# A change to a kernel

A Trainium2 kernel in raw Bass. Each change is traced through the code before it is run; then its result is given, and at the end why.

## The inputs

From the reference program:

~~~python
D_MODEL = 2048
BATCH = 1
SEQ = 256
DEPTH = 1
HEAD_DIM = 128
N_HEADS_DIFF = 6
N_HEADS_MOBA = 4
N_HEADS_DIL = 6
N_SELF_HEADS = N_HEADS_DIFF + N_HEADS_MOBA + N_HEADS_DIL
W_DIFF = N_HEADS_DIFF * HEAD_DIM
W_MOBA = N_HEADS_MOBA * HEAD_DIM
W_DIL = N_HEADS_DIL * HEAD_DIM
MIX_WIDTH = W_DIFF + W_MOBA + W_DIL
DIFF_QK_DIM = HEAD_DIM // 2
Q_BLOCK = 128
MOBA_BLOCK = 256
MOBA_TOPK = 3
MOBA_Q_CHUNK = 64
DIL_PAIRS = ((128, 1), (512, 4), (2048, 16))
DIL_BLOCK = 128
N_BUCKETS = 32
REL_MAX_DIST = 2048
N_MEM = 256
N_MEM_HEADS = 4
MEM_WIDTH = N_MEM_HEADS * HEAD_DIM
D_FF = 5632
CONV_WIDTH = 3
NORM_EPS = 1e-6
NEG_INF = -1e30
MIX_WIDTH_2 = D_MODEL
NSA_HEADS = 8
NSA_KV_HEADS = 2
HEAD_DIM_2 = MIX_WIDTH_2 // 2 // NSA_HEADS
NSA_WIDTH = NSA_HEADS * HEAD_DIM_2
GQA_GROUP = NSA_HEADS // NSA_KV_HEADS
KV_WIDTH = NSA_KV_HEADS * HEAD_DIM_2
ROPE_DIM = HEAD_DIM_2 // 4
ROPE_THETA = 500000.0
CMP_LEN = 32
CMP_STRIDE = 16
CMP_HIDDEN = 2 * HEAD_DIM_2
SEL_LEN = 64
def setup_inputs(seed=0):
    out = dict(first_inputs(seed))
    for name, value in second_inputs(seed + 1).items():
        if name != "x":
            out[name + "_2"] = value
    return out
def setup_inputs(seed=0):
    import zlib
    import numpy as np
    out = dict(_drawn_inputs(seed))
    spreads = {}
    factors = {'g_mix': 2.874,
     'diff_subln': 4.049,
     'g_cross': 8.0,
     'g_mem': 8.0,
     'g_ffn': 3.803,
     'conv_b': 8.0,
     'ff1_pre_g_2': 4.503,
     'ff1_post_g_2': 6.37,
     'mix_pre_g_2': 3.498,
     'mix_post_g_2': 13.6,
     'cmp_pos_k_2': 8.0,
     'nsa_gate_b_2': 50.085,
     'conv_b_2': 3.144,
     'rg_b_a_2': 54.164,
     'rg_b_i_2': 40.398,
     'attn_out_g_2': 27.918,
     'rec_out_g_2': 27.885,
     'ff2_pre_g_2': 22.925,
     'ff2_post_g_2': 37.391,
     'ple_pre_g_2': 34.612,
     'ple_post_g_2': 25.516,
     'cmp_pos_v_2': 6.571}
    for name, (base, spread) in spreads.items():
        noise = np.random.default_rng([zlib.crc32(name.encode()), seed]).standard_normal(out[name].shape)
        drawn = base * np.exp(spread * noise) if base else spread * noise
        out[name] = __import__('jax').numpy.asarray(drawn.astype(out[name].dtype))
    for name, factor in factors.items():
        out[name] = (out[name] * factor).astype(out[name].dtype)
    return out
~~~

## The kernel

This version passes the check below. Parts that the changes do not touch are left out, as marked.

~~~python
import math
from contextlib import ExitStack
import numpy as np
import concourse.bass as bass
from concourse import mybir
F32 = mybir.dt.float32
F32R = mybir.dt.float32r
I32 = mybir.dt.int32
ALU = mybir.AluOpType
ACT = mybir.ActivationFunctionType
AX_X = mybir.AxisListType.X
P = 128
T = 256
D = 2048
DC = D // P
FF = 5632
FC = FF // P
NB = 512
SLOTS = 4
# ... lines 20 to 22 left out
SCALE = 128 ** -0.5
DIFF_SCALE = 64 ** -0.5
# ... lines 25 to 32 left out
VEC_AT = {}
# ... lines 34 to 43 left out
PH = {}
_u = _c = 0
for _name, _cbs, _upc in PHASES:
    PH[_name] = dict(name=_name, u0=_u, c0=_c, cbs=_cbs, upc=_upc)
# ... lines 48 to 50 left out
LATE_AT = [8, 9, 10, 11, 5, 6, 7]
# ... lines 52 to 55 left out
HEADS = [0, 1, 2, 3, 4, 5, 10, 11, 12, 13, 14, 15, 6, 7, 8, 9]
START = [1, 5, 9, 13, 17, 21, 41, 43, 46, 48, 51, 53, 57, 59, 62, 64]
LAG = [3 if h < 6 else 2 for h in HEADS]
OUT_AT = [h if h < 6 else ([42, 43, 6, 7][h - 6] if h < 10 else 36 + h - 10) for h in range(16)]
# ... lines 60 to 66 left out
def stage_units():
    late = [("w", e, 512 * cb, u) for e, cb in ((1, 3), (2, 4), (3, 1)) for u in range(8)]
# ... lines 69 to 72 left out
    late, cmp = iter(late), iter(cmp)
# ... lines 74 to 78 left out
PAIRED = ["up", "ff1_up", "ff2_up", "ple_gate"]
# ... lines 80 to 82 left out
assert all(STAGE[k][0] in "wg" and (STAGE[k][0] == "g" or STAGE[k][1] == e) for k, e in STAGE_END.items())
TURNS_OF_ROPE = {15: (0, 8, 6), 17: (1, 0, 7), 19: (2, 2, 6), 23: (3, 12, 7), 36: (4, 16, 6), 53: (5, 4, 7), 56: (6, 6, 7)}
NSTART = [50, 54, 58, 62, 66, 70, 74, 78]
CONV0 = {58: (0, 1), 59: (2, 3), 66: (4, 5), 67: (6, 7)}
# ... lines 87 to 93 stand in the diff
    cst = np.zeros((P, NCST), np.float32)
    cst[:, CST_IDENT:CST_IDENT + P] = np.eye(P)
    q = np.arange(P)[:, None]
    k = np.arange(P)[None, :]
# ... lines 98 to 108 left out
    half = np.arange(16, dtype=np.float32)
# ... lines 110 to 116 left out
    add = np.tile(np.where(dist >= 0, 0.0, NEG), (16, 1))
# ... lines 118 to 121 left out
class Chain:
    def __init__(self, eng, sem):
        self.eng, self.sem, self.n, self.reg = eng, sem, 0, 0
    def tick(self, ins):
        ins.then_inc(self.sem, 1)
# ... lines 127 to 133 left out
        self.first, self.per, self.reg = self.n, per, i * per
# ... lines 135 to 137 left out
def run_blocks(eng, ph, block, chain=None, per=0, peel=0):
# ... lines 139 to 153 left out
def program(nc, a, out):
    with ExitStack() as ctx:
        base = 16512
        at = {}
# ... lines 158 to 169 left out
        WHL = sb("WHL", "wh", [P, 2, SLOTS, 1024], F32R)
        wh, wl = WHL[:, 0, :, :], WHL[:, 1, :, :]
        X = sb("X", "x", [P, DC, T])
        OPR = sb("OPR", "op", [P, DC, 2, T], F32R)
        OPF = sb("OPF", "op", [P, 8192])
        HR = sb("HR", "h", [P, FC, 2, T], F32R)
        HF = sb("HF", "h", [P, FC * 512])
        HFc = HF[:, :].rearrange("p (c t) -> p c t", t=T)
        vec = sb("vec", "vec", [P, NVEC])
        T1 = sb("T1", "t1", [P, 4, T])
        T2 = sb("T2", "t2", [P, 4, T])
        S = sb("S", "s", [P, 2688])
        RSTD = sb("RSTD", "rstd", [P, T])
        RSTDM = sb("RSTDM", "rstd_mem", [P, T])
        ident = sb("ident", "ident", [P, P])
        ones = sb("ones", "ones", [P, P])
        SM = sb("SM", "sm", [P, 64])
        acc = ctx.enter_context(nc.psum_tensor("acc", [P, 8, 512], F32))
        rtab_dram = nc.dram_tensor("rtab", [16, 512], F32)
        def sem(name):
            return ctx.enter_context(nc.semaphore(name))
        raw_part = [sem(f"raw_part{i}") for i in range(SLOTS)]
        raw_full = [sem(f"raw_full{i}") for i in range(SLOTS)]
        hi_done, lo_done, units_used = sem("hi_done"), sem("lo_done"), sem("units_used")
        t1_full, acc_free = sem("t1_full"), sem("acc_free")
        xs_hi, xs_lo = sem("xs_hi"), sem("xs_lo")
# ... lines 196 to 200 left out
        colsum_ready, stat_ready = sem("colsum_ready"), sem("stat_ready")
        sq_done, sq_added = sem("sq_done"), sem("sq_added")
        var_ready, rstd_ready = sem("var_ready"), sem("rstd_ready")
        root_ready, row_ready = sem("root_ready"), sem("row_ready")
# ... lines 205 to 207 left out
        half_c = sem("half_c")
        half_mm = sem("half_mm")
        half_t1, half_y, post_sq, first_x = sem("half_t1"), sem("half_y"), sem("post_sq"), sem("first_x")
# ... lines 211 to 226 left out
        p_out = sem("p_out")
# ... lines 228 to 237 left out
        n_tp, n_pt, n_o, n_of = sem("n_tp"), sem("n_pt"), sem("n_o"), sem("n_of")
        r_c0, r_xc, r_hi, r_lo = sem("r_c0"), sem("r_xc"), sem("r_hi"), sem("r_lo")
        head_sq = sem("head_sq")
        r_ev, r_sig, r_h, y_done = sem("r_ev"), sem("r_sig"), sem("r_h"), sem("y_done")
# ... lines 242 to 248 stand in the diff
        def bank_of(g):
            return 4 * ((g + 1) % 2) if g < PH["in_c"]["c0"] else 4 * (g % 2)
        def t1_count(g):
            return g + 1 - (0 if g < 3 else 13 if g < 18 else 14 if g < 76 else 31)
        def stat_bank(ph):
            return bank_of(ph["c0"] + (1 if ph["name"] in PAIRED + ["ple_gb"] else 0)) + 3
# ... lines 255 to 269 left out
        def post_bank(name):
            return 7 if name == "mix_post" else (bank_of(last_of(PH[UNDER[name]])) + 4) % 8 + 3
        def row_of(name):
            return acc[:, post_bank(name), T:2 * T]
        ROOT, RECIP = SM[:, 58:60], SM[:, 62:64]
        def proj_bank(c):
            last = bank_of(last_of(PH["ff2_down"]))
# ... lines 277 to 282 stand in the diff
        NORMS = ["mix", "mem", "cross", "ffn", "final", "ff1_pre", "ff1_post", "mix_pre",
                 "attn", "rec", "mix_post", "ff2_pre", "ff2_post", "ple_pre", "ple_post"]
        N = {n: i for i, n in enumerate(NORMS)}
        PRE = {n: i for i, n in enumerate(["mix", "cross", "ffn", "ff1_pre", "mix_pre", "ff2_pre", "ple_pre"])}
        POOLED = {n: i for i, n in enumerate(n for n in NORMS if n not in PRE and n not in ("attn", "rec"))}
        OPS = [("mix", 16), ("attn1", 13), ("mem", 16), ("cross", 16), ("catt", 4), ("ffn", 16),
               ("ff1", 16), ("mixp", 16), ("nsa", 16), ("ff2", 16), ("p", 1), ("ple", 16), ("pl", 1)]
        FIRST_X = {n: i for i, n in enumerate(["mix_pre", "ff2_pre", "ple_pre"])}
        GG = SM[:, 0:16]
        POSTS = {n: i for i, n in enumerate(["final", "ff1_post", "mix_post", "ff2_post", "ple_post"])}
# ... lines 293 to 297 left out
        XS = {}
# ... lines 299 to 321 left out
        NMX, SUM, RZ = 0, 16, 32
# ... lines 323 to 350 left out
        WIN = T2f[:, 0:960]
# ... lines 352 to 362 left out
        LA = HFc[:, ZX:ZX + 8, :]
        IX = HF[:, CBR + 1616:CBR + 3664].rearrange("p (c t) -> p c t", t=T)
        A_ = OPF[:, 0:2048].rearrange("p (c t) -> p c t", t=T)
        SPC = [8, 16, 24, 32, 48]
        NSUM = [16, 40]
# ... lines 368 to 370 left out
        def _(sp):
# ... lines 372 to 413 left out
            for s in range(56):
                col, r = NB * LATE_AT[s // 8] - 256, s % 8
# ... lines 416 to 428 left out
            for n in range(16):
                u, col = n // 2, 0 if n % 2 else 1024
                load(PH["in_c"]["u0"] + n, 0,
                     a["w_in_2"][256 * u:256 * u + 256, col:col + NB].rearrange("(k p) n -> p k n", p=P))
            for s, unit in enumerate(STAGE):
                if s < 8:
                    continue
                if unit[0] == "w":
                    _, _, col, u = unit
# ... lines 438 to 459 left out
            for n, (first, last) in enumerate(OUT_GROUPS):
                sp.wait_ge(out_done, n + 1)
                sp.dma_start(out.rearrange("(c p) t -> p c t", p=P)[:, first:last, :], X[:, first:last, :])\
                  .then_inc(out_stored, 16)
            sp.wait_ge(out_stored, 16 * len(OUT_GROUPS))
        @block.tensor
        def _(pe):
            def stat(name, src, bank=7, wait=True):
                pe.wait_ge(colsum_ready, N[name] + 1)
                pe.wait_ge(ones_set, 3)
                pe.matmul(acc[:, bank, 0:T], ones[:, :], src, start=True, stop=True).then_inc(stat_ready, 1)
                if wait:
                    pe.wait_ge(var_ready, N[name] + 1)
            colsum = S[:, 1024:1280]
            def keep_busy(name, n):
                x = T1R[:, 0:2, :] if name == "mix_post" else OPR[:, 0, :, :] if name == "ple_post" else HR[:, 0, :, :]
                for _ in range(n):
                    pe.matmul(acc[:, post_bank(name) - 3, :], x[:, 0, 0:P], x, start=True, stop=True)
# ... lines 478 to 491 stand in the diff
                                   start=first and h == 0, stop=last, skip_group_check=True)
                return mm
            def spread(name):
                pe.wait_ge(root_ready, POSTS[name])
                for h in range(2):
                    mm = pe.matmul(row_of(name)[:, P * h:P * h + P], RECIP[:, h:h + 1].to_broadcast([P, P]), ident[:, :],
                                   start=h == 0, stop=True, skip_group_check=True)
                mm.then_inc(row_ready, 1)
            def post_stat(name):
                pe.wait_ge(colsum_ready, N[name] + 1)
                pe.wait_ge(acc_free, last_of(PH[UNDER[name]]))
                token_sums(name, colsum, True, False)
# ... lines 504 to 511 stand in the diff
                    for k in range(2):
                        pe.wait_ge(post_sq, 3 * POSTS[name] + (2 + k if h else 1))
                        at = 512 * h + T * k
# ... lines 515 to 538 stand in the diff
                pe.matmul(acc[:, stat_bank(ph), 0:T], ones[:, :], colsum, start=True, stop=True).then_inc(stat_ready, 1)
            def v_products(s, u, b):
                for k in range(2):
                    x = OPR[:, 2 * u + k, :, :]
                    w_hi, w_lo = wh[:, s, k * NB:(k + 1) * NB], wl[:, s, k * NB:(k + 1) * NB]
                    for t in range(2):
                        hi, lo = x[:, 0, t * P:(t + 1) * P], x[:, 1, t * P:(t + 1) * P]
                        pe.matmul(acc[:, b + t, :], hi, w_hi, start=u == 0 and k == 0, stop=False)
                        pe.matmul(acc[:, b + t, :], hi, w_lo, start=False, stop=False)
                        mm = pe.matmul(acc[:, b + t, :], lo, w_hi, start=False, stop=u == 7 and k == 1)
                return mm
            def gemm(name, opr, ready, tiles=4, norm=None, after=None, cross=False, half=None, post=False):
# ... lines 551 to 553 left out
                late = 0 if name == "ple_gb" else 2 if name in PAIRED else 1
                def block(c, i):
                    paired = name in PAIRED and isinstance(i, int) and c == 0
                    if name in PAIRED and isinstance(i, int) and c == 1:
                        return
                    g = ph["c0"] + c
                    if g == 1:
# ... lines 561 to 567 stand in the diff
                        b = bank_of(g + blk)
                        n = ph["u0"] + c * ph["upc"] + v
                        s = n % SLOTS
                        behind_final = name == "ff1_up" and paired and v == 2
                        if paired and v == (2 if name == "ff1_up" else 1):
                            pe.wait_ge(acc_free, g)
                        if behind_final:
                            pe.wait_ge(final_sum, 1)
                            pe.wait_ge(ones_set, 3)
                            pe.matmul(acc[:, b + 3, 0:T], ones[:, :], colsum, start=True, stop=True).then_inc(stat_ready, 1)
                        if name == "ple_gate" and v < 2:
                            pe.wait_ge(p_out, 3 if v else 1)
                        singly = half is not None and v == 0 and c == 0 and isinstance(i, int)
                        if not singly:
                            ready(u)
# ... lines 583 to 588 stand in the diff
                            last = u == ph["upc"] - 1 and k == chunks - 1
                            first = u == 0 and k == 0
                            for t in some:
                                col = k * width + t * P
                                if behind_final and first and t == 3:
                                    pe.wait_ge(var_ready, N["final"] + 1)
                                if t % 2 == 0 or first:
                                    pe.matmul(acc[:, b + t, :], wh[:, s, col:col + P], x,
# ... lines 597 to 603 left out
                        if post and c == ph["cbs"] - 1 and u == ph["upc"] - 1:
                            chunk(0, (0, 1))
                            chunk(1, (0, 1)).then_inc(half_mm, 1)
                            chunk(0, (2, 3))
                            mm = chunk(1, (2, 3))
                        else:
                            for k in range(chunks):
                                if singly:
                                    pe.wait_ge(xs_lo, half + k + 1)
                                mm = chunk(k, range(tiles))
                        mm.then_inc(units_used, 1)
                        if g == 1 and u == 5:
                            pe.wait_ge(cst_loaded, 16)
                            pe.wait_ge(rstd_ready, N["mix"] + 1)
# ... lines 618 to 639 left out
            def unit(n, g, ks, first, last, post=False):
                s = n % SLOTS
                pe.wait_ge(lo_done, n + 1)
                def chunk(k, some):
                    for t in some:
                        col = k * NB + t * P
                        dst, w_hi, w_lo = shared_tile(g, t), wh[:, s, col:col + P], wl[:, s, col:col + P]
                        pe.matmul(dst, w_hi, ks[k][:, 0, :], start=first and k == 0 and t % 2 == 0, stop=False,
                                  skip_group_check=True)
                        pe.matmul(dst, w_hi, ks[k][:, 1, :], start=False, stop=False, skip_group_check=True)
                        mm = pe.matmul(dst, w_lo, ks[k][:, 0, :], start=False, stop=last and k == 1,
                                       skip_group_check=True)
# ... lines 652 to 661 left out
            def scores(p):
# ... lines 663 to 668 left out
                for m in maps_of[p]:
                    if m >= 2:
                        pe.wait_ge(a_sb, m if p >= 6 else m - 1)
                    lo, hi = (64 * maps[m][1], 64 * maps[m][1] + 64) if h < 6 else (0, P)
# ... lines 673 to 963 left out
            for s, item in enumerate(STAGE):
# ... lines 965 to 967 left out
                if item[0] == "w":
                    _, e, _, u = item
                    first, last = u == (4 if e == 8 else 0), u == (3 if e == 8 else 7)
# ... lines 971 to 999 left out
            for n in range(16):
# ... lines 1001 to 1003 left out
                pe.wait_ge(xs_lo, XS["nsa"] + 2 * u + 2)
                unit(PH["wo_a"]["u0"] + n, PH["wo_a"]["c0"] + c, [OPR[:, 8 + 2 * u + k, :, :] for k in range(2)],
                     u == 0, u == 3)
                if n == 3:
                    stat("attn", colsum, wait=False)
            for n in range(16):
# ... lines 1010 to 1012 left out
                pe.wait_ge(xs_lo, XS["nsa"] + 8 + 2 * u + 2)
                unit(PH["wo_r"]["u0"] + n, PH["wo_r"]["c0"] + c, [OPR[:, 2 * u + k, :, :] for k in range(2)],
                     u == 0, u == 3, post=n == 15)
                if n == 2:
                    pe.wait_ge(var_ready, N["attn"] + 1)
                    stat("rec", colsum, wait=False)
            pe.wait_ge(var_ready, N["rec"] + 1)
            post_stat("mix_post")
# ... lines 1021 to 1031 stand in the diff
            act.dma_start(SM[0:24, 56:57], a["gate_b"]).then_inc(gb_loaded, 16)
            act.dma_start(ident[:, :], a["cst"][:, 0:P]).then_inc(cst_loaded, 16)
            act.dma_start(HF[0:32, 0:16], a["table"]).then_inc(tab_loaded, 16)
            act.dma_start(HF[0:32, 512:1024], a["onehot"]).then_inc(tab_loaded, 16)
# ... lines 1036 to 1038 left out
            def split(u, i, upc=0):
                s = u % SLOTS
                act.wait_ge(raw_full[s], i * (2 * upc * 16 // SLOTS) + 16 * (u // SLOTS + 1))
                if u >= SLOTS:
                    act.wait_ge(units_used, i * (2 * upc) + (u - SLOTS + 1))
                if 32 <= u < 40:
                    act.wait_ge(raw_part[s], 16 * ((u - 32) // SLOTS + 1))
                act.activation(wh[:, s, :], raw[:, s, :], ACT.Copy).then_inc(hi_done, 1)
            def splits(ph, c, i, first=0, end=None):
                for u in range(first, ph["upc"] if end is None else end):
                    n = ph["u0"] + c * ph["upc"] + u + LEAD
                    if n < UNITS:
                        split(n, i, ph["upc"])
                    if ph["name"] == "down" and c >= 1 and 8 <= u < 12:
                        operand_hi(4 * (c - 1) + u - 8)
            def operand_hi(k):
# ... lines 1055 to 1058 left out
                act.activation(OPR[:, k, 0, :], X[:, k, :], ACT.Copy, scale=GG[:, k:k + 1]).then_inc(xs_hi, 1)
            def take(ph, c, i, tiles=4, used=None):
                g = ph["c0"] + c
                if used is None:
                    act.wait_ge(units_used, i * (2 * ph["upc"]) + (ph["u0"] + (c + 1) * ph["upc"]))
                else:
                    act.wait_ge(units_used, used)
                if g >= 1:
                    act.wait_ge(acc_free, i * 2 + g)
                b = bank_of(g)
                act.activation(T1[:, 0:tiles, :], acc[:, b:b + tiles, T:2 * T], ACT.Copy).then_inc(t1_full, 1)
            def take_two(ph):
                u0 = ph["u0"]
                split(u0 + 16, 0)
                split(u0 + 17, 0)
                take(ph, 0, 0, used=u0 + 15)
                split(u0 + 18, 0)
                take(ph, 1, 0)
                split(u0 + 19, 0)
# ... lines 1078 to 1081 left out
            def take_halves(ph, name):
                g = last_of(ph)
                b = bank_of(g)
                act.wait_ge(acc_free, g)
                act.wait_ge(half_mm, POSTS[name] + 1)
                act.activation(T1[:, 0:2, :], acc[:, b:b + 2, T:2 * T], ACT.Copy).then_inc(half_t1, 1)
                act.wait_ge(units_used, ph["u0"] + ph["cbs"] * ph["upc"])
                act.activation(T1[:, 2:4, :], acc[:, b + 2:b + 4, T:2 * T], ACT.Copy).then_inc(t1_full, 1)
            def post_squares(name):
                src, done, count = last_quarter(name)
                act.wait_ge(colsum_ready, N[name] + 1)
                for h in range(2):
                    if h == 0:
                        act.wait_ge(half_y, POSTS[name] + 1)
                    else:
                        act.wait_ge(done, count)
                        for c in (2, 3):
                            act.activation(S[:, T * c:T * c + T], src[:, c, :], ACT.Square).then_inc(post_sq, 1)
                        return
                    act.activation(S[:, 512 * h:512 * (h + 1)], src[:, 2 * h:2 * h + 2, :].rearrange("p c t -> p (c t)"),
                                   ACT.Square).then_inc(post_sq, 1)
            def gemm(name, after=lambda c, i: None, tiles=4, norm=None, post=None):
                ph = PH[name]
                def block(c, i):
                    first = norm and isinstance(i, int) and c == 0
                    if name in PAIRED and c < 2:
                        if c == 0:
                            take_pair(ph, norm)
                            after(0, 0)
                            after(1, 0)
                        return
                    if name == "w_in" and c >= 3:
                        splits(ph, c, i)
                        return
                    if post and c == 3:
                        splits(ph, c, i, 0, ph["upc"] - 2)
                        act.activation(SM[:, 57:58], SM[:, 60:61], ACT.Sqrt)
                        splits(ph, c, i, ph["upc"] - 2, ph["upc"] - 1)
                        take_halves(ph, post)
                        post_squares(post)
                        return
                    if not first:
                        splits(ph, c, i, 1 if norm and isinstance(i, int) and c == (2 if name in PAIRED else 1) else 0)
                    take(ph, c, i, tiles)
                    if first:
                        split(ph["u0"] + ph["upc"] + LEAD, 0)
                        std(norm, bank=stat_bank(ph))
                    after(c, i)
                run_blocks(act, ph, block, peel=2 if post else 1 if norm else 0)
            def std(name, width=D, bank=7, factor=1.0):
                act.wait_ge(stat_ready, N[name] + 1)
                act.wait_ge(ones_set, 3)
                act.activation(S[:, 2304:2304 + T], acc[:, bank, 0:T], ACT.Sqrt, scale=1.0 / (width * factor * factor),
                               bias=SM[:, 60:61] if factor == 1.0 else SM[:, 61:62]).then_inc(var_ready, 1)
            def post_std(name, factor=1.0):
                act.wait_ge(stat_ready, N[name] + 1)
                act.wait_ge(ones_set, 3)
                act.activation(ROOT, acc[:, post_bank(name), 0:T:P], ACT.Sqrt, scale=1.0 / (D * factor * factor),
                               bias=SM[:, 60:61] if factor == 1.0 else SM[:, 61:62]).then_inc(var_ready, 1)
# ... lines 1141 to 1437 left out
            for s in range(8, 84):
# ... lines 1439 to 1463 left out
                if s == 49:
                    act.wait_ge(gb_loaded, 16)
                    act.wait_ge(acc_free, g0 + 5)
                    act.activation(HFc[0:24, ZG, :], HFc[0:24, ZG, :], ACT.Sigmoid,
                                   bias=SM[0:24, 56:57]).then_inc(gt_sig, 1)
# ... lines 1469 to 1474 left out
                if s in CONV0:
                    act.wait_ge(acc_free, g0 + (6 if s < 60 else 7))
                    for k in CONV0[s]:
                        act.activation(XC[:, k, :], HFc[:, ZX + k, :], ACT.Identity,
                                       scale=v("conv_w_2", 24 + k), bias=v("conv_b_2", k)).then_inc(r_c0, 1)
# ... lines 1480 to 1498 left out
            for n in range(16):
# ... lines 1500 to 1513 left out
                if n == 6:
                    act.wait_ge(r_a, 2)
                    act.activation(LA, LA, ACT.Exp, scale=2.0).then_inc(r_a, 1)
                if n == 7:
                    act.wait_ge(r_w, 1)
                    act.activation(XC, LA, ACT.Sqrt).then_inc(r_sw, 1)
# ... lines 1520 to 1535 left out
            def early_p(c, i):
                if c == 0:
                    act.dma_start(PF, a["p"].rearrange("(c p) t -> p c t", p=P)).then_inc(p_loaded, 16)
                if c == 1:
                    act.wait_ge(p_loaded, 16)
                    act.activation(OPR[:, P_OP:P_OP + 2, 0, :], PF, ACT.Copy).then_inc(xs_hi, 1)
            gemm("ff2_down", early_p, post="ff2_post")
            act.dma_start(HF[:, 12288:12800].rearrange("p (c t) -> p c t", t=T),
                          a["p"].rearrange("(c p) t -> p c t", p=P)).then_inc(p_loaded, 16)
            split(PH["ple_gate"]["u0"], 0)
            post_std("ff2_post", 0.5)
            proj_copy(0)
            prep(lambda c: X[:, c, :], "ple_pre_g_2", lambda c: OPR[:, c, 0, :], "ple_pre", PH["ple_gate"], "ple_pre")
            act.wait_ge(p_loaded, 32)
# ... lines 1550 to 1587 stand in the diff
            def bc(ap2, n):
                return ap2.rearrange("p (x t) -> p x t", x=1).to_broadcast([ap2.shape[0], n, T])
            def split(u, i, upc=0):
                s = u % SLOTS
                dve.wait_ge(hi_done, i * (2 * upc) + (u + 1))
                dve.tensor_tensor(wl[:, s, :], raw[:, s, :], wh[:, s, :].bitcast(F32), ALU.subtract)\
                   .then_inc(lo_done, 1)
            def splits(ph, c, i, first=0, end=None):
                for u in range(first, ph["upc"] if end is None else end):
                    n = ph["u0"] + c * ph["upc"] + u + LEAD
                    if n < UNITS:
                        split(n, i, ph["upc"])
                    if ph["name"] == "down" and c >= 1 and 8 <= u < 12:
                        operand_lo(4 * (c - 1) + u - 8)
            def operand_lo(k):
                if k == 0:
                    dve.wait_ge(gg_ready, 1)
                dve.wait_ge(xs_hi, XS["ff1"] + k + 1)
                dve.scalar_tensor_tensor(OPR[:, k, 1, :], X[:, k, :], GG[:, k:k + 1], OPR[:, k, 0, :].bitcast(F32),
                                         ALU.mult, ALU.subtract).then_inc(xs_lo, 1)
            def collect(ph, c, i, dst, tiles=4):
                g = ph["c0"] + c
                dve.wait_ge(t1_full, i * 2 + t1_count(g))
                b = bank_of(g)
                dve.tensor_tensor(dst, acc[:, b:b + tiles, 0:T], T1[:, 0:tiles, :], ALU.add).then_inc(acc_free, 1)
            def collect_half(ph, name, h, dst, done):
                g = last_of(ph)
                b = bank_of(g) + 2 * h
                if h == 0:
                    dve.wait_ge(half_t1, HALF_T1[name])
                else:
                    dve.wait_ge(t1_full, t1_count(g))
                dve.tensor_tensor(dst, acc[:, b:b + 2, 0:T], T1[:, 2 * h:2 * h + 2, :], ALU.add).then_inc(done, 1)
            def early_fold(name):
                dve.wait_ge(ssq_done, POOLED[name] + 1)
                chain(dve.tensor_tensor(S[:, 2048:2560], S[:, 0:512], S[:, 512:1024], ALU.add))
                dve.tensor_tensor(S[:, 1024:1280], S[:, 2048:2304], S[:, 2304:2560], ALU.add)\
                   .then_inc(colsum_ready, 1)
            def collected(ph, c, i):
                dve.wait_ge(acc_free, i * 2 + (ph["c0"] + c + 1))
            def v_rows(g, used, b, at):
# ... lines 1629 to 1631 left out
                for t in range(2):
                    ins = dve.tensor_scalar(HFc[:, 4 * at:4 * at + 4, P * t:P * t + P],
# ... lines 1634 to 1636 left out
            def gemm(name, evac, norm=None, post=None):
                ph = PH[name]
                def block(c, i):
# ... lines 1640 to 1644 left out
                    else:
# ... lines 1646 to 1654 left out
                        elif post and c == 3:
                            last = ph["upc"] - 1
# ... lines 1657 to 1660 left out
                        else:
                            late = 2 if name in PAIRED else 1
# ... lines 1663 to 1672 left out
            def collect_two(ph, dst):
                u0 = ph["u0"]
                split(u0 + 16, 0)
                split(u0 + 17, 0)
                collect(ph, 0, 0, dst[0])
                split(u0 + 18, 0)
                collect(ph, 1, 0, dst[1])
                split(u0 + 19, 0)
# ... lines 1681 to 1733 left out
            def rstd(name, dst=RSTD):
                n = N[name]
                dve.wait_ge(var_ready, n + 1)
                dve.reciprocal(dst[:, :], S[:, 2304:2304 + T]).then_inc(rstd_ready, 1)
                dve.wait_ge(rstd_ready, n + 1)
            def post_rstd(name):
                dve.wait_ge(var_ready, N[name] + 1)
                dve.reciprocal(RECIP, ROOT).then_inc(root_ready, 1)
                dve.wait_ge(row_ready, POSTS[name])
# ... lines 1743 to 2027 left out
                        taps(0, 0, T2, n, lambda: split(ph["u0"] + 22, 0))
# ... lines 2029 to 2332 left out
                    dve.tensor_tensor(HFc[:, 4 * c:4 * c + 4, :], shared_tiles(ph["c0"] + c), bc(RSTD[:, :], 4),
                                      ALU.mult).then_inc(acc_free, 1)
# ... lines 2335 to 2352 left out
            def wo_r_halves(ph):
                for h in range(2):
# ... lines 2355 to 2359 left out
                    dve.tensor_tensor(t, shared_tiles(ph["c0"] + 3)[:, 2 * h:2 * h + 2, :], bc(RSTDM[:, :], 2), ALU.mult)\
# ... lines 2361 to 2365 left out
                    dve.tensor_tensor(y, y, t, ALU.add).then_inc(wo_done if h else half_y, 1)
            ph = PH["wo_r"]
            for n in range(16):
                if n == 13:
                    early_fold("mix_post")
                if n % 4 == 3:
# ... lines 2372 to 2374 left out
                    else:
                        dve.wait_ge(units_used, ph["u0"] + n + 1)
                        dve.tensor_tensor(T2[:, :, :], shared_tiles(ph["c0"] + c), bc(RSTDM[:, :], 4), ALU.mult)\
# ... lines 2378 to 2390 left out
            def y_and_p(ph, c, i, halves=None):
                plain_y(ph, c, i, halves)
                if c == 1:
                    dve.wait_ge(xs_hi, XS["p"] + 1)
                    dve.tensor_tensor(OPR[:, P_OP:P_OP + 2, 1, :], PF, OPR[:, P_OP:P_OP + 2, 0, :].bitcast(F32),
                                      ALU.subtract).then_inc(xs_lo, 1)
            gemm("ff2_down", y_and_p, post="ff2_post")
            split(PH["ple_gate"]["u0"], 0)
            post_rstd("ff2_post")
            prep_x(XS["ple"], "ple_pre_g_2", PH["ple_gate"], "ple_pre",
                   post_norm("ff2_post", Y, 0, "ff2_post_g_2", ssq_src, SRC["ple_pre"]))
# ... lines 2402 to 2458 stand in the diff
            ssq = S[:, 0:1024].rearrange("p (c t) -> p c t", t=T)
            sq = S[:, 1024:2048].rearrange("p (c t) -> p c t", t=T)
            def squares(name, groups, ready, first, step=1):
                n = N[name]
                if n >= 1:
                    gp.wait_ge(var_ready, n)
                for g, src in enumerate(groups):
                    gp.wait_ge(ready, first + step * g)
                    if g == 0:
                        ins = gp.tensor_tensor(ssq, src, src, ALU.mult)
                    else:
                        chain(gp.tensor_tensor(sq, src, src, ALU.mult))
                        ins = gp.tensor_tensor(ssq, ssq, sq, ALU.add)
                    if g + 1 < len(groups):
                        chain(ins)
                ins.then_inc(ssq_done, 1)
            def four(t, first=0, n=4):
                return [t[:, first + 4 * g:first + 4 * g + 4, :] for g in range(n)]
            Y = OPF[:, 4096:8192].rearrange("p (c t) -> p c t", t=T)
            MEM = HF[:, MEMF:MEMF + 4096].rearrange("p (c t) -> p c t", t=T)
            gp.wait_ge(xs_lo, XS["attn1"] + 13)
            squares("mem", four(MEM), mem_loaded, 16, 0)
            squares("final", four(X, n=3), ssq_src, SRC["final"] + 1)
# ... lines 2482 to 2488 stand in the diff
            "w_ple_gate_2", "w_ple_proj_2"]
def kernel(**inputs):
    import numpy as _np
# ... lines 2492 to 2512 left out
~~~

## The check

Each version is built for the chip and then run in the instruction-level simulator with its race detector on. The run must end, and the outputs must be finite and agree with the reference within bounds. A version can fail by a data race, a semaphore race, a deadlock, NaN or inf, wrong values, a read of memory that it has not written, or a refusal by the build. The simulator fills memory that was never written with NaN and refuses most reads of bytes that still belong to an earlier tile.

## Change 1, to the kernel above

~~~diff
--- before.py
+++ after.py
@@ -87,7 +87,7 @@
 TAPS = {60: 0, 61: 1, 62: 2, 63: 3, 68: 4, 69: 5, 70: 6, 71: 7}
 RG_BANKS = [2, 3, 7, 2, 3, 7, 2, 3]
 XC_LO = [8, 9, 10, 11, 14, 15, 18, 19]
-OUT_GROUPS = [(0, 4), (4, 8), (8, 12), (12, 14), (14, 16)]
+OUT_GROUPS = [(0, 4), (12, 14), (4, 8), (8, 12), (14, 16)]
 CST_IDENT, CST_MASK, CST_CMP01, CST_SWAP, CST_FREQ = 0, 128, 128 + 414, 128 + 444, 128 + 444 + 32
 NCST = CST_FREQ + 1
 def shape_constants():
@@ -242,7 +242,7 @@
         r_ps, sp_e, sp_es, r_ix, r_la, r_a, r_w, r_sw, r_gel, r_out = (
             sem("r_ps"), sem("sp_e"), sem("sp_es"), sem("r_ix"), sem("r_la"), sem("r_a"), sem("r_w"), sem("r_sw"), sem("r_gel"),
             sem("r_out"))
-        pg_pre, pg_sig = sem("pg_pre"), sem("pg_sig")
+        out_ps, pg_sig = sem("out_ps"), sem("pg_sig")
         out_done, y_scaled = sem("out_done"), sem("y_scaled")
         y_part = sem("y_part")
         YG = HFc[:, 52:68, :]
@@ -277,6 +277,23 @@
             return ((last + 4) % 8, last, last + 2)[c]
         P_RAW, P_OP = 2048, 5
         PF = OPF[:, P_RAW:P_RAW + 512].rearrange("p (c t) -> p c t", t=T)
+        TOKENS = ["ple_gate", "ple_gb"]
+        Y_SQ, Y_SUM = SM[:, 0:8], SM[:, 12:14]
+        GATE_ROOT, GATE_RSTD = SM[:, 10:12], SM[:, 8:10]
+        DIAG = S[:, 2304:2560].rearrange("p (t k) -> p t k", k=P)
+        PAIRS = [0, 2, 1, 3, 6, 4, 7, 5]
+        TURN = {2 * q + k: 2 * n + k for n, q in enumerate(PAIRS) for k in range(2)}
+        def gate_bank(c):
+            ph = PH[TOKENS[c // 2]]
+            return bank_of(ph["c0"] + c % 2) + 2 * (c // 2)
+        def gate_at(c):
+            return HF[:, 1024 * c:1024 * c + 1024].rearrange("p (t n) -> p t n", n=NB)
+        def y_at(c):
+            return HF[:, 5120 + 1024 * c:6144 + 1024 * c].rearrange("p (t n) -> p t n", n=NB)
+        def out_chunk(c):
+            first, second = gate_bank(0), gate_bank(1)
+            bank = [first + 2, first + 3, second, second + 1, second + 2, second + 3, first, first + 1][c // 2]
+            return acc[:, bank, T * (c % 2):T * (c % 2) + T]
         def v(name, c=0, n=1):
             s = VEC_AT[name] + c
             return vec[:, s:s + n]
@@ -478,14 +495,15 @@
             def proj_part(c, k, some):
                 s = (PH["ple_p"]["u0"] + c) % SLOTS
                 x = OPR[:, P_OP + k, :, :]
+                w_hi, w_lo = wh[:, s, k * NB:(k + 1) * NB], wl[:, s, k * NB:(k + 1) * NB]
                 for t in some:
-                    col = k * NB + t * P
-                    dst = acc[:, proj_bank(c) + t // 2, (t % 2) * T:(t % 2) * T + T]
-                    w_hi, w_lo = wh[:, s, col:col + P], wl[:, s, col:col + P]
-                    pe.matmul(dst, w_hi, x[:, 0, :], start=k == 0 and t % 2 == 0, stop=False, skip_group_check=True)
-                    pe.matmul(dst, w_hi, x[:, 1, :], start=False, stop=False, skip_group_check=True)
-                    mm = pe.matmul(dst, w_lo, x[:, 0, :], start=False, stop=k == 1, skip_group_check=True)
+                    mm = token_products(acc[:, proj_bank(c) + t, :], x, t, w_hi, w_lo, k == 0, k == 1)
                 return mm
+            def token_products(dst, x, t, w_hi, w_lo, first, last):
+                hi, lo = x[:, 0, t * P:(t + 1) * P], x[:, 1, t * P:(t + 1) * P]
+                pe.matmul(dst, hi, w_hi, start=first, stop=False)
+                pe.matmul(dst, hi, w_lo, start=False, stop=False)
+                return pe.matmul(dst, lo, w_hi, start=False, stop=last)
             def token_sums(name, src, first, last):
                 for h in range(2):
                     mm = pe.matmul(acc[:, post_bank(name), P * h:P * h + P], src[:, P * h:P * h + P], ones[:, :],
@@ -504,8 +522,8 @@
                 if name == "ff2_post":
                     pe.wait_ge(xs_lo, XS["p"] + 1)
                     pe.wait_ge(lo_done, PH["ple_p"]["u0"] + 1)
-                    proj_part(0, 0, range(4))
-                    proj_part(0, 1, (0, 1))
+                    proj_part(0, 0, (0, 1))
+                    proj_part(0, 1, (0,))
                 else:
                     keep_busy(name, 12 if name == "ple_post" else 5 if name == "ff1_post" else 8)
                 for h in range(2):
@@ -515,24 +533,32 @@
                         mm = token_sums(name, S[:, at:at + T], False, h == 1 and k == 1)
                 mm.then_inc(stat_ready, 1)
                 if name == "ff2_post":
-                    proj_part(0, 1, (2, 3)).then_inc(units_used, 1)
+                    proj_part(0, 1, (1,)).then_inc(units_used, 1)
                 elif name != "ple_post":
                     keep_busy(name, 2)
                 spread(name)
                 if name == "ff2_post":
                     pe.wait_ge(half_y, POSTS[name] + 1)
                     pe.wait_ge(lo_done, PH["ple_p"]["u0"] + 2)
-                    proj_part(1, 0, range(4))
-                    proj_part(1, 1, range(4)).then_inc(units_used, 1)
+                    proj_part(1, 0, (0, 1))
+                    proj_part(1, 1, (0, 1)).then_inc(units_used, 1)
                     pe.wait_ge(acc_free, last_of(PH[UNDER[name]]) + 1)
                     pe.wait_ge(lo_done, PH["ple_p"]["u0"] + 3)
-                    proj_part(2, 0, range(4))
-                    proj_part(2, 1, range(4)).then_inc(units_used, 1)
+                    proj_part(2, 0, (0, 1))
+                    proj_part(2, 1, (0, 1)).then_inc(units_used, 1)
                 elif name != "ple_post":
                     keep_busy(name, 5 if name == "final" else 7)
                 if name != "ple_post":
                     pe.wait_ge(rstd_ready, N[name] + 1)
             def late_stat(norm, ph):
+                if norm == "ple_pre":
+                    pe.wait_ge(p_out, 3)
+                    pe.wait_ge(colsum_ready, N[norm] + 1)
+                    for h in range(2):
+                        mm = pe.matmul(acc[:, stat_bank(ph), P * h:P * h + P], colsum[:, P * h:P * h + P], ones[:, :],
+                                       start=h == 0, stop=True, skip_group_check=True)
+                    mm.then_inc(stat_ready, 1)
+                    return
                 pe.wait_ge(acc_free, ph["c0"] + (2 if ph["name"] in PAIRED else 0 if ph["name"] == "ple_gb" else 1))
                 pe.wait_ge(colsum_ready, N[norm] + 1)
                 pe.wait_ge(ones_set, 3)
@@ -561,7 +587,7 @@
                         pe.wait_ge(rt_sb, 1)
                     if g == 2:
                         pe.wait_ge(col_sb, 1)
-                    if g >= 2:
+                    if g >= 2 and name != "ple_gb":
                         pe.wait_ge(acc_free, i * 2 + (g - 1))
                     for v in range(2 * ph["upc"] if paired else ph["upc"]):
                         blk, u = turn_of(name, v) if paired else (0, v)
@@ -583,6 +609,18 @@
                         pe.wait_ge(lo_done, i * (2 * ph["upc"]) + (n + 1))
                         if name == "w_in" and c >= 3:
                             v_products(s, u, b).then_inc(units_used, 1)
+                            continue
+                        if name in TOKENS:
+                            for k in range(2):
+                                if singly:
+                                    pe.wait_ge(xs_lo, half + k + 1)
+                                for t in range(2):
+                                    mm = token_products(acc[:, gate_bank(2 * TOKENS.index(name) + c + blk) + t, :],
+                                                        OPR[:, 2 * u + k, :, :], t, wh[:, s, k * NB:(k + 1) * NB],
+                                                        wl[:, s, k * NB:(k + 1) * NB], u == 0 and k == 0, u == 7 and k == 1)
+                            mm.then_inc(units_used, 1)
+                            if norm and c == late and u == 1:
+                                late_stat(norm, ph)
                             continue
                         def chunk(k, some):
                             x = opr(chunks * u + k)
@@ -1021,11 +1059,28 @@
             gemm("ff2_up", *from_op(XS["ff2"]), half=XS["ff2"], norm="ff2_pre")
             gemm("ff2_down", *from_hidden(2), post=True)
             post_stat("ff2_post")
-            from_p = (lambda k: HR[:, 8 + k, :, :]), (lambda u: pe.wait_ge(xs_lo, XS["pl"] + 1))
             gemm("ple_gate", *from_op(XS["ple"]), half=XS["ple"])
             gemm("ple_gb", *from_op(XS["ple"]), norm="ple_pre")
-            gemm("ple_pl", *from_p, post=True)
-            post_stat("ple_post")
+            pe.wait_ge(xs_lo, XS["pl"] + 1)
+            pe.wait_ge(pg_sig, 1)
+            n = PH["ple_pl"]["u0"]
+            s = n % SLOTS
+            pe.wait_ge(lo_done, n + 1)
+            for t in range(2):
+                for k in range(2):
+                    mm = token_products(acc[:, gate_bank(0) + t, :], HR[:, 8 + k, :, :], t, wh[:, s, k * NB:(k + 1) * NB],
+                                        wl[:, s, k * NB:(k + 1) * NB], k == 0, k == 1)
+                mm.then_inc(units_used if t else half_mm, 1)
+            pe.wait_ge(pg_sig, 4)
+            for _ in range(9):
+                pe.matmul(acc[:, gate_bank(3) + 1, :], OPR[:, 0, 0, 0:P], OPR[:, 0, :, :], start=True, stop=True)
+            pe.wait_ge(root_ready, POSTS["ple_post"])
+            for q in PAIRS:
+                for c in (2 * q, 2 * q + 1):
+                    for t in range(2):
+                        mm = pe.matmul(out_chunk(c)[:, P * t:P * t + P], y_at(c // 4)[:, t, P * (c % 4):P * (c % 4) + P],
+                                       DIAG[:, t, :], start=c % 2 == 0 and t == 0, stop=True, skip_group_check=True)
+                    mm.then_inc(out_ps, 1)
         @block.scalar
         def _(act):
             act.dma_start(vec[:, :], a["vec"]).then_inc(vec_loaded, 16)
@@ -1550,38 +1605,54 @@
             act.activation(HR[:, 8:10, 0, :], HF[:, 12288:12800].rearrange("p (c t) -> p c t", t=T),
                            ACT.Copy).then_inc(xs_hi, 1)
             def sigmoid(c):
-                act.wait_ge(pg_pre, c + 1)
-                act.activation(HFc[:, 4 * c:4 * c + 4, :], HFc[:, 4 * c:4 * c + 4, :], ACT.Sigmoid).then_inc(pg_sig, 1)
-            def scale_y(g):
-                act.wait_ge(y_done, g + 1)
-                for c in range(4 * g, 4 * g + 4):
-                    ins = act.activation(YG[:, c, :], HFc[:, 20 + c, :], ACT.Copy, scale=v("ple_post_g_2", c))
-                ins.then_inc(y_scaled, 1)
+                act.wait_ge(rstd_ready, N["ple_pre"] + 1)
+                act.wait_ge(units_used, PH["ple_gate"]["u0"] + (15, 16, 24, 32)[c])
+                for t in range(2):
+                    ins = act.activation(gate_at(c)[:, t, :], acc[:, gate_bank(c) + t, :], ACT.Sigmoid,
+                                         scale=GATE_RSTD[:, t:t + 1])
+                ins.then_inc(pg_sig, 1)
+            def y_square(c, t):
+                if c < 3 or t:
+                    act.wait_ge(y_done, c + 1)
+                else:
+                    act.wait_ge(half_y, POSTS["ple_post"] + 1)
+                at = 17408 + 512 * (4 * t + c)
+                return act.activation(HF[:, at:at + 512], y_at(c)[:, t, :], ACT.Square,
+                                      accum_out=Y_SQ[:, 4 * t + c:4 * t + c + 1])
+            def y_squares(c):
+                y_square(c, 0)
+                y_square(c, 1)
             ga, gb = PH["ple_gate"], PH["ple_gb"]
-            take_two(ga)
+            for n in range(16, 20):
+                split(ga["u0"] + n, 0)
             splits(gb, 0, 0, 0, 1)
-            std("ple_pre", bank=stat_bank(gb))
+            act.wait_ge(stat_ready, N["ple_pre"] + 1)
+            act.activation(GATE_ROOT, acc[:, stat_bank(gb), 0:T:P], ACT.Sqrt, scale=1.0 / D, bias=SM[:, 60:61])\
+               .then_inc(var_ready, 1)
             splits(gb, 0, 0, 1, 2)
             sigmoid(0)
             splits(gb, 0, 0, 2, 3)
             sigmoid(1)
             splits(gb, 0, 0, 3)
-            take(gb, 0, 0)
             splits(gb, 1, 0, 0, 1)
             sigmoid(2)
             splits(gb, 1, 0, 1, 4)
-            scale_y(0)
+            y_squares(0)
             splits(gb, 1, 0, 4, 6)
-            scale_y(1)
+            y_squares(1)
             splits(gb, 1, 0, 6)
-            take(gb, 1, 0)
-            take_halves(PH["ple_pl"], "ple_post")
+            y_squares(2)
             sigmoid(3)
-            act.activation(SM[:, 62:63], SM[:, 60:61], ACT.Sqrt)
-            post_squares("ple_post")
-            post_std("ple_post")
-            scale_y(2)
-            scale_y(3)
+            act.activation(SM[:, 57:58], SM[:, 60:61], ACT.Sqrt)
+            y_square(3, 0)
+            y_square(3, 1).then_inc(post_sq, 1)
+            act.wait_ge(stat_ready, N["ple_post"] + 1)
+            act.activation(ROOT, Y_SUM, ACT.Sqrt, scale=1.0 / D, bias=SM[:, 60:61]).then_inc(var_ready, 1)
+            for c in range(4, 12):
+                act.wait_ge(out_ps, TURN[c] + 1)
+                ins = act.activation(YG[:, c, :], out_chunk(c), ACT.Copy, scale=v("ple_post_g_2", c))
+                if c % 4 == 3:
+                    ins.then_inc(y_scaled, 1)
         @block.vector
         def _(dve):
             chain = Chain(dve, dve_chain)
@@ -2402,57 +2473,54 @@
             dve.wait_ge(xs_hi, XS["pl"] + 1)
             dve.tensor_tensor(HR[:, 8:10, 1, :], HF[:, 12288:12800].rearrange("p (c t) -> p c t", t=T),
                               HR[:, 8:10, 0, :].bitcast(F32), ALU.subtract).then_inc(xs_lo, 1)
-            def gate(c):
-                return HFc[:, 4 * c:4 * c + 4, :]
-            def proj(c):
-                return HFc[:, 20 + 4 * c:24 + 4 * c, :]
-            def apply_rstd(c):
-                dve.tensor_tensor(gate(c), gate(c), bc(RSTD[:, :], 4), ALU.mult).then_inc(pg_pre, 1)
             def gated(c):
                 dve.wait_ge(pg_sig, c + 1)
-                dve.tensor_tensor(proj(c), proj(c), gate(c), ALU.mult).then_inc(y_done, 1)
+                dve.tensor_tensor(y_at(c), y_at(c), gate_at(c), ALU.mult).then_inc(y_done, 1)
             ga, gb = PH["ple_gate"], PH["ple_gb"]
-            collect_two(ga, [gate(0), gate(1)])
+            for n in range(16, 20):
+                split(ga["u0"] + n, 0)
             splits(gb, 0, 0, 0, 1)
-            collected(ga, 1, 0)
             dve.wait_ge(p_out, 3)
-            rstd("ple_pre")
-            apply_rstd(0)
-            splits(gb, 0, 0, 1, 2)
-            apply_rstd(1)
-            splits(gb, 0, 0, 2, 3)
+            dve.wait_ge(var_ready, N["ple_pre"] + 1)
+            dve.reciprocal(GATE_RSTD, GATE_ROOT).then_inc(rstd_ready, 1)
+            splits(gb, 0, 0, 1, 3)
             gated(0)
             splits(gb, 0, 0, 3, 4)
             gated(1)
             splits(gb, 0, 0, 4)
-            collect(gb, 0, 0, gate(2))
-            collected(gb, 0, 0)
-            apply_rstd(2)
             splits(gb, 1, 0, 0, 2)
             gated(2)
             splits(gb, 1, 0, 2)
-            early_fold("ple_post")
-            collect(gb, 1, 0, gate(3))
-            collected(gb, 1, 0)
-            apply_rstd(3)
-            for h in range(2):
-                t = T2[:, 2 * h:2 * h + 2, :]
-                collect_half(PH["ple_pl"], "ple_post", h, t, acc_free if h else half_c)
-                if h == 0:
-                    dve.wait_ge(pg_sig, 4)
-                    dve.wait_ge(half_c, 3)
+            dve.wait_ge(pg_sig, 4)
+            for t in range(2):
+                if t == 0:
+                    dve.wait_ge(half_mm, POSTS["ple_post"] + 1)
                 else:
-                    collected(PH["ple_pl"], 0, 0)
-                dve.tensor_tensor(HFc[:, 32 + 2 * h:34 + 2 * h, :], t, HFc[:, 12 + 2 * h:14 + 2 * h, :], ALU.mult)\
-                   .then_inc(y_done if h else half_y, 1)
-            post_rstd("ple_post")
-            for n, (first, last) in enumerate(OUT_GROUPS):
-                k = last - first
-                dve.wait_ge(y_scaled, first // 4 + 1)
-                if n >= 1:
-                    dve.wait_ge(out_done, n)
-                chain(dve.tensor_tensor(T2[:, 0:k, :], YG[:, first:last, :], bc(row_of("ple_post"), k), ALU.mult))
-                dve.tensor_tensor(X[:, first:last, :], X[:, first:last, :], T2[:, 0:k, :], ALU.add).then_inc(out_done, 1)
+                    dve.wait_ge(units_used, PH["ple_pl"]["u0"] + 1)
+                dve.tensor_tensor(y_at(3)[:, t, :], acc[:, gate_bank(0) + t, :], gate_at(3)[:, t, :], ALU.mult)\
+                   .then_inc(y_done if t else half_y, 1)
+            dve.wait_ge(post_sq, 3 * POSTS["ple_post"] + 1)
+            dve.tensor_reduce(Y_SUM, Y_SQ.rearrange("p (t c) -> p t c", c=4), AX_X, ALU.add).then_inc(stat_ready, 1)
+            dve.wait_ge(var_ready, N["ple_post"] + 1)
+            chain(dve.reciprocal(RECIP, ROOT))
+            for t in range(2):
+                ins = dve.tensor_scalar(DIAG[:, t, :], ident[:, :], RECIP[:, t:t + 1], None, ALU.mult)
+            ins.then_inc(root_ready, 1)
+            def add_chunks(some):
+                for c in some:
+                    dve.wait_ge(out_ps, TURN[c] + 1)
+                    ins = dve.scalar_tensor_tensor(X[:, c, :], out_chunk(c), v("ple_post_g_2", c), X[:, c, :],
+                                                   ALU.mult, ALU.add)
+                ins.then_inc(out_done, 1)
+            def add_group(g):
+                dve.wait_ge(y_scaled, g)
+                x = X[:, 4 * g:4 * g + 4, :]
+                dve.tensor_tensor(x, x, YG[:, 4 * g:4 * g + 4, :], ALU.add).then_inc(out_done, 1)
+            add_chunks(range(0, 4))
+            add_chunks((12, 13))
+            add_group(1)
+            add_group(2)
+            add_chunks((14, 15))
         @block.gpsimd
         def _(gp):
             chain = Chain(gp, gp_chain)
@@ -2482,7 +2550,6 @@
             squares("ff1_post", four(Y, n=3), acc_free, PH["ff1_down"]["c0"] + 1)
             squares("mix_post", four(HFc, n=3), wo_done, 1)
             squares("ff2_post", four(Y, n=3), acc_free, PH["ff2_down"]["c0"] + 1)
-            squares("ple_post", four(HFc, 20, 3), y_done, 1)
 MATRICES = ["w_in", "w_out", "w_cq", "w_ckv", "w_co", "w_up", "w_down", "ff1_w_gate_2", "ff1_w_up_2",
             "ff1_w_down_2", "w_in_2", "cmp_k_w1_2", "cmp_k_w2_2", "cmp_v_w1_2", "cmp_v_w2_2",
             "rg_w_a_2", "rg_w_i_2", "w_out_2", "ff2_w_gate_2", "ff2_w_up_2", "ff2_w_down_2",
~~~

### Trace

1. Hunks in order.
- `OUT_GROUPS` reordered to (0,4),(12,14),(4,8),(8,12),(14,16); the stores of `X` are gated by `out_done`.
- `pg_pre` is replaced by `out_ps`.
- New views: `Y_SQ` SM 0:8, `Y_SUM` SM 12:14, `GATE_ROOT` SM 10:12, `GATE_RSTD` SM 8:10, `DIAG` S 2304:2560, `gate_at` HF 0:4096, `y_at` HF 5120:9216; also `gate_bank`, `out_chunk`, `TURN`.
- `proj_part` becomes token-major through `token_products`, two banks per block; the calls in `post_stat` follow.
- `late_stat("ple_pre")`: token-major sums, gated by `p_out` 3.
- `gemm`: no `acc_free` gate for `ple_gb`; a TOKENS branch.
- PE tail: `ple_pl` products, nine filler matmuls, `DIAG` matmuls, `out_ps`.
- ACT: sigmoid from PSUM, `y_square` with `accum_out`, `ROOT`, `YG` copies.
- DVE: `collect*` removed, `gated`, reduce, `DIAG`, `add_chunks`, `add_group`.
- Pool: `squares("ple_post", ...)` removed.

2. Banks. Let first = `gate_bank(0)` = `bank_of(ga c0)` and second the other half. `ple_gate` is paired with two blocks: `sigmoid` counts units u0+15, 16, 24, 32. So gb c0 = ga c0 + 2, with the same parity. `gate_bank(1)` = second, `gate_bank(2)` = first+2, `gate_bank(3)` = second+2. `stat_bank(gb)` = `bank_of(c0+1)+3` = second+3. With `late` = 0 the sum is written at c=0, u=1 of `ple_gb`. Taking first = 0: the gates use 0-1, 4-5, 2-3, 6-7, the statistic uses 7, and `out_chunk` pairs use 2,3,4,5,6,7,0,1.

3. Layout of the projection. `proj_part` now leaves [token, 512 features] in banks `proj_bank(c)+t`. The old form filled the same two banks with four feature chunks of 256. `proj_copy` is among the lines left out. The old `proj(c)` was `HFc[:, 20+4c:24+4c]`, that is HF 5120+1024c, the same bytes as `y_at(c)`. A two-bank copy therefore lands as [t, n], and the address agrees with the new reader.

4. Can gate block 3 overwrite the statistic in bank 7 before ACT reads it? PE runs it as units ga u0+24..31, each behind `pe.wait_ge(lo_done, ... n + 1)`. `split` gates on `units_used >= u-3` with 4 slots, and the prologue splits up to u0+19 before the block starting at u0+16, so LEAD is 4. ACT issues `splits(gb,0,0,0,1)` (unit +20) and then the `GATE_ROOT` activation with `var_ready`. DVE waits on `var_ready` before its split of unit +21, so `lo_done` for +24 comes after that read. The bank is free in time.

5. Sigmoid reads against PE writes. `sigmoid(0)` and `(1)` read banks 0-1 and 4-5 while PE writes 2-3. `sigmoid(2)` reads 2-3 after `units_used` +24 while PE writes 6-7. `ple_pl` writes 0-1 after `pg_sig` 1. The fillers write bank 7 after `pg_sig` 4. The scale `GATE_RSTD` is covered by `rstd_ready` at N+1. No two engines meet in one bank here. Without the `acc_free` gate, banks 2-3 were last read by `proj_copy`, and the `ple_gate` units with v<2 wait on `p_out` 1 and 3.

6. Counts. `colsum_ready`, `stat_ready` and `var_ready` each still get one increment for `ple_pre`. For `ple_post`, `stat_ready` now comes from the DVE reduce and `var_ready` from `ROOT`. `post_sq`: four earlier posts give 12 at three each, `y_square(3,1)` gives 13, and DVE waits for `3*4+1`. `half_mm` reaches 5 at t=0 of `ple_pl`, and DVE waits for 5. `half_y` is 5 and `y_done` is 4 after the last gate product, matching the waits in `y_square(3, t)`. `root_ready`: `spread` waits for `POSTS[name]`, so the count after `ple_post` is 4, and the new PE wait is also 4, raised after both `DIAG` writes. `y_scaled` reaches 1 at c=7 and 2 at c=11, against `add_group(1)` and `(2)`. `out_done` rises in the order of the new `OUT_GROUPS`. Every wait has its increment.

7. Squares scratch. `at` = 17408+512(4t+c) runs to 21504, inside HF's 44×512 = 22528 columns, and begins where `YG` (52×256 = 13312 to 17408) ends. `Y_SQ` overlays `GG`, whose last use is long before `ple_post`. `Y_SQ` rearranged (t c) matches the index 4t+c. The reduce waits on `post_sq` from the last ACT square. `RECIP` is chained before it serves as a scalar. `DIAG` overlays the `std` row, which `ple_pre` no longer uses.

8. Output matmuls. PE order of pairs is q = 0,2,1,3,6,4,7,5, so `out_ps` rises once per chunk: c = 0,1,4,5,2,3,6,7,12,13,8,9,14,15,10,11 give 1..16. `TURN`: c0→0, c1→1, c4→2, c5→3, c2→4, c3→5, up to c11→15. Each matmul gives [feature, token] = yᵀ·diag(rstd), with `start` only on the first write of a bank. The later writes use disjoint columns with the bits cleared, the idiom that the Trainium skill, PSUM — Partial Sum Buffer, allows. Banks 0-1 are reused after `root_ready`, which follows DVE's read of them. The values and the reuse hold.

9. Do the readers wait for the whole bank? Chunks 2q and 2q+1 share one bank: `acc[:, bank, T*(c%2):...]`. In `add_chunks(range(0,4))`, c=0 does `dve.wait_ge(out_ps, TURN[c] + 1)`, which is 1. That count is raised by the last matmul of chunk 0. PE then goes straight on to chunk 1, two matmuls into columns 256:512 of the same bank 2 over all 128 partitions, with no gate. DVE's `scalar_tensor_tensor` reads columns 0:256 of bank 2 at that point. Nothing orders the read against those writes: the value that would do so is 2. The Trainium skill, PSUM — Partial Sum Buffer, states that two engines on one bank × quadrant collide even at disjoint columns, and that guarding must be by bank and not by address.

10. The same pattern at the other readers. ACT c=4 waits for 3 while chunk 5 (raising 4) writes bank 4. DVE c=2 waits for 5 while chunk 3 writes bank 3. ACT c=6, 8, 10 wait for 7, 11, 15. DVE c=12, 14 wait for 9, 13. Every even chunk is released one count early. Odd chunks wait for the full pair. ACT holds q=2,3,4,5 and DVE holds q=0,1,6,7, so those two engines never share a bank. The conflict is with TensorE only.

11. Does any printed line close it? After `root_ready` DVE has nothing before `add_chunks`, and ACT has nothing between `ROOT` and its loop. PE has no wait inside the `PAIRS` loop. The bytes are disjoint, so a check made purely by address would see no overlap. The check counts a PSUM bank conflict as a data race, however. The old `take`/`collect` code kept readers off banks under write.

12. Remaining points. The operands are legal: at most one PSUM tensor input per DVE instruction, fp32 throughout the `DIAG` matmul, N=512 per bank. Space does not grow. The stores to `out` follow `out_done` 1..5 correctly.

13. Weighing. Counts, layouts and bank reuse close. The open fault is the unordered read of an even chunk against TensorE's write of the odd chunk in the same bank, first at DVE chunk 0 in bank `first+2`. It is unordered on every schedule. The forecast is a data race by PSUM bank conflict. The remaining chance of a pass rests on the detector tracking bytes rather than banks for this pairing.

Verdict before the run: it fails with a data race (chance of passing: 36 in 100).

### Result

The version failed with a data race.

~~~text
PsumBankConflict: PSUM bank conflict (core 0): DVE READ(acc) and the earlier PE WRITE(acc) both use PSUM bank 6, partitions 0-31, and nothing orders them: the earlier instruction is PE instruction #19107 and engine DVE is only synchronized with PE instructions through #19105.
Prior Instruction I-17017 :  PE Matmult out=[dt.float32@acc_set+3456:[[4096, 128], [1, 128]]] in=[dt.float32@S_59_set+2432:[[2688, 128], [1, 128]], dt.float32@HF_55_set+5760:[[22528, 128], [1, 128]]] start_tensor_calc=False stop_tensor_calc=True tile_size=(128, 128) tile_position=(0, 0)  update:S[out_ps]++1
Current Instruction I-23972 : DVE TensorScalarPtr wait:S[out_ps]>=1 out=[dt.float32@X_51_set:[[4096, 128], [1, 256]]] in=[dt.float32@acc_set+3072:[[4096, 128], [1, 256]], dt.float32@vec_56_set+449:[[529, 128], [1, 1]], dt.float32@X_51_set:[[4096, 128], [1, 256]]] op0=AluOpType.mult reverse0=False op1=AluOpType.add reverse1=False apply_transpose=False is_tensor_scalar_addr=False is_scalar_tensor_tensor=True is_tensor_tensor_scan=False negate_second_output=False 
~~~

## Trying a fix

Steps 9 and 10 found this. DVE's read at `acc_set+3072` is chunk 0 in bank 6, released by `out_ps>=1`. PE #19107 writes `acc_set+3456`, chunk 1's second token half in the same bank. DVE is synchronized only through #19105. Both consumers must wait for the odd chunk's count.

~~~diff
--- before.py
+++ after.py
@@ -1650,5 +1650,5 @@
             act.activation(ROOT, Y_SUM, ACT.Sqrt, scale=1.0 / D, bias=SM[:, 60:61]).then_inc(var_ready, 1)
             for c in range(4, 12):
-                act.wait_ge(out_ps, TURN[c] + 1)
+                act.wait_ge(out_ps, TURN[c | 1] + 1)
                 ins = act.activation(YG[:, c, :], out_chunk(c), ACT.Copy, scale=v("ple_post_g_2", c))
                 if c % 4 == 3:
@@ -2509,5 +2509,5 @@
             def add_chunks(some):
                 for c in some:
-                    dve.wait_ge(out_ps, TURN[c] + 1)
+                    dve.wait_ge(out_ps, TURN[c | 1] + 1)
                     ins = dve.scalar_tensor_tensor(X[:, c, :], out_chunk(c), v("ple_post_g_2", c), X[:, c, :],
                                                    ALU.mult, ALU.add)
~~~

`TURN[c | 1] + 1` gives chunks 0 and 1 the count 2, chunks 4 and 5 the count 4, and so on to 16. Each reader then starts after all four matmuls of its bank, and PE never returns to that bank. PE waits on no reader inside the `PAIRS` loop, so no cycle arises. ACT and DVE hold different banks. A pass is likely; a value or ordering fault in the new tail could still have been hidden. Chance of passing: 86 in 100.

The patched version passed the check.

The pass (not run on a chip) confirms that the two waits together close the conflict at bank 6. The patch cures the fault: both readers start after the last matmul into their bank. It gives up only the overlap of an even chunk's read with its odd partner's matmuls, which the bank rule forbids. No run tested the `act.wait_ge` hunk alone, so its need rests on the code. No other printed place needs mending.

## Why change 1 failed

The rule comes from the message and from the Trainium skill, PSUM — Partial Sum Buffer, which agree: two engines on one bank × quadrant collide even at disjoint columns, so the guard goes by bank.

Before the change, the output loop read SBUF and `row_of("ple_post")`, whose single `row_ready` increment sits on the last `spread` matmul, after both halves of the row.

A chip would be harmed when the accesses overlap: that page reports status 1004 and mostly wrong data for colliding readers.

The trace in hindsight. Step 9 decided it. One side claim is false, in step 5: `ple_gate` follows `ff2_down` in the block count, as its `acc_free` and `p_out` waits indicate, so `proj_bank` gives banks 0-1, 4-5 and 6-7 in the trace's numbering, and `proj_copy` never read banks 2-3. The fault does not rest on it. "Taking first = 0" was an assumption; the message's bank 6 gives first = 4, and "bank `first+2`" holds. Step 10's waits (3, 5, 7, 11, 15, 9, 13) recount correctly; the repair raises each by one, ACT's included, though no run shows those conflicts. Step 3 rested on the left-out `proj_copy`, and step 4 inferred LEAD; the patched version leaves the code behind these steps and step 5 unchanged. The doubt of step 13 is settled: the detector tracks banks.

To carry over. Where a change packs several matmul outputs into one PSUM bank and signals each separately, check that every ScalarE or VectorE access is ordered against every TensorE write into the same bank × quadrant, not only against the writes of its own columns. Either the reader waits for the count of the last such write, as here, or TensorE waits for the reader before it writes there again.
